# A change to a kernel

A Trainium2 kernel in Tile for eight cores. Each change is traced through the code before it is run; then its result is given, and at the end why.

## The inputs

From the reference program:

~~~python
D_MODEL = 1024
BATCH = 1
SEQ = 256
DEPTH = 2
PLE_DIM = 256
D_FF = 2816
DA_QK_DIM = 64
DA_V_DIM = 2 * DA_QK_DIM
DA_HEADS = (D_MODEL // 2) // DA_V_DIM
DA_WIDTH = DA_HEADS * DA_V_DIM
SSM_GROUP = 16
SSM_WIDTH = D_MODEL // 4
SSM_GROUPS = SSM_WIDTH // SSM_GROUP
SSM_STATE = 64
SA_HEAD_DIM = 64
SA_WIDTH = D_MODEL // 4
SA_HEADS = SA_WIDTH // SA_HEAD_DIM
IDX_HEADS = 8
IDX_DIM = 32
TOPK_MAX = 256
REL_BUCKETS = 32
REL_MAX_DIST = 128
N_ATT_HEADS = DA_HEADS + SA_HEADS
Q_BLOCK = 128
D_MIX = DA_WIDTH + SSM_WIDTH + SA_WIDTH
ALPHA = (2 * DEPTH) ** 0.25
BETA = (8 * DEPTH) ** -0.25
LN_EPS = 1e-5
IN_SIZES = (DA_HEADS * 2 * DA_QK_DIM, DA_HEADS * 2 * DA_QK_DIM, DA_HEADS * DA_V_DIM,
            SSM_WIDTH,
            SA_HEADS * SA_HEAD_DIM, SA_HEAD_DIM, SA_HEAD_DIM,
            IDX_HEADS * IDX_DIM, IDX_DIM, IDX_HEADS)
IN_COLS = sum(IN_SIZES)
kernel_name = "hybrid_diffattn_s5_dsa_macaron_deepnorm"
~~~

The reference program's inputs, by name, type and shape, before any split over the cores:

~~~text
x: bfloat16 [1, 256, 1024]
p: bfloat16 [2, 1, 256, 256]
rel_bias: bfloat16 [32, 8]
ffn1_w_gate: bfloat16 [2, 1024, 2816]
ffn1_w_up: bfloat16 [2, 1024, 2816]
ffn1_w_down: bfloat16 [2, 2816, 1024]
ln1_g: bfloat16 [2, 1024]
ln1_b: bfloat16 [2, 1024]
w_in: bfloat16 [2, 1024, 2472]
w_o: bfloat16 [2, 1024, 1024]
da_lam_q1: bfloat16 [2, 64]
da_lam_k1: bfloat16 [2, 64]
da_lam_q2: bfloat16 [2, 64]
da_lam_k2: bfloat16 [2, 64]
da_subln_g: bfloat16 [2, 128]
ssm_lam_re: bfloat16 [2, 16, 64]
ssm_lam_im: bfloat16 [2, 16, 64]
ssm_log_dt: bfloat16 [2, 16]
ssm_b_re: bfloat16 [2, 16, 64, 16]
ssm_b_im: bfloat16 [2, 16, 64, 16]
ssm_c_re: bfloat16 [2, 16, 16, 64]
ssm_c_im: bfloat16 [2, 16, 16, 64]
ssm_d: bfloat16 [2, 256]
ssm_w_glu: bfloat16 [2, 256, 256]
ln2_g: bfloat16 [2, 1024]
ln2_b: bfloat16 [2, 1024]
ffn2_w_gate: bfloat16 [2, 1024, 2816]
ffn2_w_up: bfloat16 [2, 1024, 2816]
ffn2_w_down: bfloat16 [2, 2816, 1024]
ple_w_proj: bfloat16 [2, 256, 1024]
ple_w_gate: bfloat16 [2, 1024, 1024]
ln3_g: bfloat16 [2, 1024]
ln3_b: bfloat16 [2, 1024]
~~~

## The kernel

This version passes the check below. Parts that the changes do not touch are left out, as marked.

~~~python
import math
import ml_dtypes
import numpy as np
from concourse import bass, mybir
BF = mybir.dt.bfloat16
F32 = mybir.dt.float32
AF = mybir.ActivationFunctionType
ALU = mybir.AluOpType
AX = mybir.AxisListType
GROUPS = [list(range(8))]
MESH = ("core_a", "core_b", "hbm")
DEPTH, D, SEQ, FS, OWN = 2, 1024, 256, 352, 32
ALPHA = (2 * DEPTH) ** 0.25
EPS = 1e-5
BIG = 1e30
HT = [(0, 128), (128, 128), (256, 96)]
TWO_PI = 6.283185
def input_shard_spec():
    col = (None, None, MESH)
    row = (None, MESH, None)
    return {
        "ffn1_w_gate": col, "ffn1_w_up": col, "ffn1_w_down": row,
        "ffn2_w_gate": col, "ffn2_w_up": col, "ffn2_w_down": row,
        "ple_w_proj": col, "ple_w_gate": col,
        "ssm_lam_re": row, "ssm_lam_im": row, "ssm_log_dt": (None, MESH),
        "ssm_b_re": (None, MESH, None, None), "ssm_b_im": (None, MESH, None, None),
        "ssm_c_re": (None, MESH, None, None), "ssm_c_im": (None, MESH, None, None),
        "ssm_d": (None, MESH),
    }
def _bucket(n):
    if n < 16:
        return n
    v = 16 + int(np.float32(np.log(np.float32(n) / np.float32(16))) / np.float32(math.log(8.0)) * np.float32(16))
    return min(v, 31)
# ... lines 35 to 57 left out
def kernel(tc, ins, outs):
# ... lines 59 to 62 left out
    with ExitStack() as st:
        E = st.enter_context
        cp = E(tc.sbuf_pool(name="cp", bufs=1))
        wp = E(tc.sbuf_pool(name="wp", bufs=1))
        ap_ = E(tc.sbuf_pool(name="act", bufs=1))
        dp = E(tc.tile_pool(name="dp", bufs=1, space=bass.MemoryType.DRAM))
        psA = E(tc.psum_pool(name="psA", bufs=8))
        ET = mybir.EngineType
        E(tc.manual_schedule(engines={ET.PE, ET.Activation, ET.DVE, ET.SP, ET.Pool}))
        T = nc.tensor
        V = nc.vector
        S = nc.scalar
        P = nc.gpsimd
        LD = nc.sync
        def big(name="pa"):
            return psA.tile([128, 512], F32, name="pa")
        def small(dt=F32):
            return psA.tile([128, 512 if dt == F32 else 1024], dt, name="pa")
        SYNC = mybir.DependencyInfo(mybir.DependencyClass.Sync, mybir.DependencyReason.DATA)
        def after(inst, anchor):
            tc.add_manual_dep(inst.ins, anchor.ins.name, SYNC, reason="pacing")
        junk = cp.tile([128, 8], F32, name="junk")
        V.memset(junk[:], 0.0)
        onec = cp.tile([128, 1], F32, name="onec")
        V.memset(onec[:], 1.0)
        mhalf = cp.tile([128, 1], F32, name="mhalf")
        V.memset(mhalf[:], -0.5)
        wrm = cp.tile([128, 512], BF, name="wrm")
        V.memset(wrm[:], 0.0)
        S.activation(junk[:, 0:1], junk[:, 1:2], AF.Exp)
        cst = cp.tile([128, 1152], BF, name="cst")
        kc = nc.inline_tensor(_constants(), name="kernel_consts")
        xt = cp.tile([128, 2, D], BF, name="xt")
# ... lines 96 to 99 left out
        sp16 = cp.tile([128, 3, 2], BF, name="sp16")
        def load_rates():
            for i, n in enumerate(["ssm_lam_re", "ssm_lam_im"]):
                LD.dma_start(out=sp16[:, i, :], in_=ins[n].rearrange("l g p -> (g p) l"), allow_slow_non_contiguous=True)
            ldt = ins["ssm_log_dt"]
            for g in range(2):
                LD.dma_start(out=sp16[64 * g:64 * g + 64, 2, :],
                             in_=bass.AP(ldt.tensor, ldt.offset + g, [[0, 64], [2, 2]]), allow_slow_non_contiguous=True)
        ident = cst[:, 0:128]
# ... lines 109 to 113 left out
        W = {}
        def make_loads(l):
            w = ins["w_in"][l].rearrange("(k p) f -> p k f", p=128)
            L = {}
            def add(key, name, shape, us, parts):
                def mk(i, part):
                    def go():
                        if (key, l) not in W or i == 0:
                            W[(key, l)] = wp.tile(shape, BF, name=name)
                        return part(W[(key, l)])
                    return go
                L[key] = [(mk(i, p), us) for i, p in enumerate(parts)]
# ... lines 126 to 162 left out
        def enqueue(l, items):
            queue.extend((l, k, i) for k, i in items)
        def issue(anchor):
            l, k, i = queue.pop(0)
            go, us = loads[l][k][i]
            d = go()
            if anchor is not None:
                after(d, anchor)
            return us
        credit = [0.0]
        def pump(anchor, us):
            credit[0] += us
            while queue and credit[0] > 0:
                credit[0] -= issue(anchor)
            if not queue:
                credit[0] = 0.0
        def enqueue_mix(l):
            enqueue(l, whole(l, "wsa") + whole(l, "wuk") + whole(l, "wkv") + whole(l, "wq")
                    + whole(l, "p16") + whole(l, "pp16") + whole(l, "wgl") + whole(l, "wo"))
        gate_anchor = [None]
        def wait_for(l, *keys):
            while any(q[0] == l and q[1] in keys for q in queue):
                issue(gate_anchor[0])
        enqueue(0, ffn_order(1))
        for i in range(7):
            issue(None)
            if i == 1:
                load_rates()
        LD.dma_start(out=cst[:, 128:1152], in_=kc[:, 128:1152])
        enqueue_mix(0)
        tio = cp.tile([128, 256], F32, name="tio")
        P.iota(tio[:], pattern=[[1, 256]], base=0, channel_multiplier=0, allow_small_or_imprecise_dtypes=True)
        for _ in range(4):
            issue(None)
        tab = cp.tile([33, 10], BF, name="tab")
        V.memset(tab[:], 0.0)
        V.memset(tab[32:33, :], 1.0)
        P.dma_start(out=tab[0:32, 0:8], in_=ins["rel_bias"])
        lamv = cp.tile([2, 4, 64], BF, name="lamv")
        for i, n in enumerate(["da_lam_q1", "da_lam_k1", "da_lam_q2", "da_lam_k2"]):
            P.dma_start(out=lamv[:, i], in_=ins[n])
        bb16 = cp.tile([128, 2, 2, 16], BF, name="bb16")
        for i, n in enumerate(["ssm_b_re", "ssm_b_im"]):
            P.dma_start(out=bb16[:, :, i, :], in_=ins[n].rearrange("l g p c -> (g p) l c"))
        cc16 = cp.tile([32, 2, 2, 64], BF, name="cc16")
        for i, n in enumerate(["ssm_c_re", "ssm_c_im"]):
            P.dma_start(out=cc16[:, :, i, :], in_=ins[n].rearrange("l g c p -> (g c) l p"))
        dsk16 = cp.tile([32, 2], BF, name="dsk16")
        P.dma_start(out=dsk16[:], in_=ins["ssm_d"].rearrange("l c -> c l"), allow_slow_non_contiguous=True)
        lnraw = cp.tile([128, 128], BF, name="lnraw")
# ... lines 213 to 215 left out
        subg = cp.tile([128, 2, 128], F32, name="subg")
        subr = cp.tile([128, 2, 128], BF, name="subr")
        sg = ins["da_subln_g"]
        P.dma_start(out=subr[:], in_=bass.AP(sg.tensor, sg.offset, [[0, 128], [128, 2], [1, 128]]))
        vpid = V.partition_id()
        def warm(rhs, n):
            pw = small()
            for _ in range(n):
                T.matmul(pw[:], lhsT=rhs[:, 0:128], rhs=rhs, start=True, stop=True)
        warm(wrm[:], 9)
        xg0 = [cp.tile([128, 8, 4, 32], BF, name=f"xg0{i}") for i in range(2)]
        for tt in range(2):
            for a in range(2):
# ... lines 229 to 233 left out
                if a == 0:
                    V.tensor_copy(ov, iv)
                else:
                    S.activation(ov, iv, AF.Copy)
        sp = cp.tile([128, 3, 2], F32, name="sp")
        V.tensor_copy(sp[:], sp16[:])
        lr, li_ = sp[:, 0, :], sp[:, 1, :]
        dt = cp.tile([128, 2], F32, name="dt")
        S.activation(dt[:], sp[:, 2, :], AF.Exp)
        lrd = cp.tile([128, 2], F32, name="lrd")
        V.tensor_tensor(lrd[:], lr, dt[:], ALU.mult)
        mag = cp.tile([128, 2], F32, name="mag")
        S.activation(mag[:], lrd[:], AF.Exp)
        S.activation(junk[:, 0:1], mag[:, 0:1], AF.Silu, scale=0.0)
        MAGIC = 12582912.0
        def frac_neg(o, i, tmp):
            V.tensor_scalar(tmp, i, MAGIC, None, ALU.add)
            V.tensor_scalar(tmp, tmp, MAGIC, None, ALU.subtract)
            V.tensor_tensor(o, tmp, i, ALU.subtract)
        cyc = cp.tile([128, 2], F32, name="cyc")
        V.tensor_tensor(cyc[:], li_, dt[:], ALU.mult)
        V.tensor_scalar(cyc[:], cyc[:], 1.0 / (2 * math.pi), None, ALU.mult)
        tmp2 = cp.tile([128, 2], F32, name="tmp2")
        fr = cp.tile([128, 2], F32, name="fr")
        frac_neg(fr[:], cyc[:], tmp2[:])
        V.tensor_scalar(fr[:], fr[:], -1.0, None, ALU.mult)
        cosT, sinT, magT, cosB, sinB = {}, {}, {}, {}, {}
        def prep_angles(l):
            ph = ap_.tile([128, 2, 256], F32, name="ee")
            V.tensor_scalar(ph[:, 0], tio[:], fr[:, l:l + 1], None, ALU.mult)
            V.tensor_scalar(ph[:, 1], ph[:, 0], 0.25, None, ALU.add)
            tm = ap_.tile([128, 2, 256], F32, name="bus")
            nf = ap_.tile([128, 2, 256], F32, name="r1")
            frac_neg(nf[:], ph[:], tm[:])
            sc = cp.tile([128, 2, 256], F32, name=f"sc{l}")
            S.activation(sc[:], nf[:], AF.Sin, scale=-TWO_PI)
            sinT[l] = sc[:, 0]
            cosT[l] = sc[:, 1]
            return sc
        def prep_rot(l, sc):
            mt = cp.tile([128, 256], F32, name=f"mt{l}")
            P.tensor_scalar(mt[:], tio[:], 0.0, mag[:, l:l + 1], ALU.mult, ALU.add)
            magT[l] = mt
            scb = cp.tile([128, 2, 256], BF, name=f"scb{l}")
            V.tensor_copy(scb[:], sc[:])
            sinB[l] = scb[:, 0]
            cosB[l] = scb[:, 1]
        sc0 = prep_angles(0)
        res0 = cp.tile([128, 8, 32], F32, name="res0")
        params = dict(bbT={}, cT={})
        def prep_ln():
            for a in range(2):
                V.tensor_copy(res0[:, 4 * a:4 * a + 4, :].unsqueeze(1), xg0[a][:, bass.ds(vpid, 1), :, :])
            pl = small(BF)
            T.transpose(pl[:, 0:128], lnraw[:], ident)
            lnp = cp.tile([128, 128], F32, name="lnp")
            V.tensor_copy(lnp[:], pl[:, 0:128])
            params["lnp"] = lnp
            pb = small()
            T.matmul(pb[0:10, :], lhsT=tab[:], rhs=onehot, start=True, stop=True)
            rev = cp.tile([10, 512], BF, name="rev")
            V.tensor_copy(rev[:], pb[0:10, :])
            rev_d = dp.tile([10, 512], BF, name="rev_d")
            LD.dma_start(out=rev_d[:], in_=rev[:])
            prep_rot(0, sc0)
            prep_ssm(0)
            params["rev_d"] = rev_d
        def load_ub():
            rev_d = params["rev_d"]
            ub = cp.tile([128, 3, 480], BF, name="ub")
            rd = rev_d[:]
            LD.dma_start(out=ub[0:64, 2, :], in_=bass.AP(rd.tensor, rd.offset + 31 + 4096, [[512, 2], [-1, 32], [1, 480]]))
            for i in range(2):
                LD.dma_start(out=ub[:, i, :], in_=bass.AP(rd.tensor, rd.offset + 31 + i * 2048, [[512, 4], [-1, 32], [1, 480]]))
            params["ub"] = ub
        lng = lambda i, l: params["lnp"][:, 16 * i + 8 * l:16 * i + 8 * l + 8]
        def prep_ssm(l):
            if l == 0:
                gm = cp.tile([32, 2], F32, name="gm")
# ... lines 313 to 317 left out
            q = cp.tile([128, 10], F32, name=f"q{l}")
# ... lines 319 to 331 left out
            bd = cp.tile([128, 2, 32], BF, name=f"bd{l}")
            P.memset(bd[:], 0.0)
            t16 = cp.tile([128, 4, 16], F32, name=f"t16{l}")
# ... lines 335 to 344 left out
            cb = cp.tile([32, 2, 2, 64], BF, name=f"cb{l}")
# ... lines 346 to 348 left out
        def prep_io(l):
            pt = small(BF)
            for i in range(2):
                T.transpose(pt[0:32, 128 * i:128 * i + 128], params[("bd", l)][:, i, :], ident)
            pt2 = small(BF)
            for i in range(2):
                T.transpose(pt2[:, 32 * i:32 * i + 32], params[("cb", l)][:, i].rearrange("p g d -> p (g d)"), cst[0:32, 0:32])
            bt = cp.tile([32, 2, 128], BF, name=f"bt{l}")
            V.tensor_copy(bt[:].rearrange("p a b -> p (a b)"), pt[0:32, 0:256])
            params["bbT"][l] = bt
            ct_ = cp.tile([128, 3, 32], BF, name=f"ct{l}")
            V.tensor_copy(ct_[:, 0], pt2[:, 0:32])
            V.tensor_scalar(ct_[:, 1:3].rearrange("p a b -> p (a b)"), pt2[:, 0:64], -1.0, None, ALU.mult)
            params["cT"][l] = ct_
        def prep_mix():
            ub = params["ub"]
            lamp = cp.tile([2, 2, 64], F32, name="lamp")
            V.tensor_tensor(lamp[:, 0], lamv[:, 0], lamv[:, 1], ALU.mult)
            V.tensor_tensor(lamp[:, 1], lamv[:, 2], lamv[:, 3], ALU.mult)
            lams = cp.tile([2, 2], F32, name="lams")
            V.tensor_reduce(lams[:], lamp[:], AX.X, ALU.add)
            lame = cp.tile([2, 2], F32, name="lame")
            S.activation(lame[:], lams[:], AF.Exp)
            dsk = cp.tile([32, 2], F32, name="dsk")
            V.tensor_copy(dsk[:], dsk16[:])
            dgs = cp.tile([32, 2, 32], BF, name="dgs")
            for l in range(2):
                V.tensor_scalar(dgs[:, l], cst[0:32, 0:32], dsk[:, l:l + 1], None, ALU.mult)
            prep_io(0)
            for l in range(2):
                li = 0.8 - 0.6 * math.exp(-0.3 * l)
                S.activation(subg[:, l], subr[:, l], AF.Copy, scale=(1.0 - li) * math.sqrt(128.0))
            lamr = cp.tile([2, 1], F32, name="lamr")
            lsel = cp.tile([2, 2], F32, name="lsel")
            V.tensor_tensor(lamr[:], lame[:, 0:1], lame[:, 1:2], ALU.subtract)
            V.tensor_copy(lsel[:], cst[0:2, 0:2])
            lo = cp.tile([2, 128], F32, name="lo")
            V.memset(lo[:], 1.0)
            V.tensor_scalar(lsel[:], lsel[:], lamr[:], None, ALU.mult)
            pb = small()
            T.matmul(pb[:, 0:2], lhsT=lo[:], rhs=lsel[:], start=True, stop=True)
            lam = cp.tile([128, 2], F32, name="lam")
            for l in range(2):
                li = 0.8 - 0.6 * math.exp(-0.3 * l)
                V.tensor_scalar(lam[:, l:l + 1], pb[:, l:l + 1], -1.0, -li, ALU.mult, ALU.add)
            nb = cp.tile([128, 2, 256], BF, name="nb")
            nbm = cp.tile([32, 256], BF, name="nbm")
            V.tensor_copy(nbm[:], ub[0:32, 2, bass.ds(224 - 32 * vpid, 256)])
            V.tensor_copy(nb[:], ub[:, 0:2, bass.ds(224 - 32 * vpid, 256)])
            params.update(dgs=dgs, lam=lam, nb=nb, nbm=nbm)
        def prep_ple(l):
            wait_for(l, "p16", "pp16")
            p16, pp16 = W[("p16", l)], W[("pp16", l)]
            pt = small(BF)
            for tt in range(2):
                for c in range(2):
                    T.transpose(pt[:, (2 * c + tt) * 128:(2 * c + tt + 1) * 128],
                                p16[:, tt, 128 * c:128 * c + 128], ident)
            pT = ap_.tile([128, 2, 256], BF, name="pT")
            S.activation(pT[:].rearrange("p a b -> p (a b)"), pt[:, 0:512], AF.Copy)
            return pT, pp16
        def ple_proj(pT, pp16):
            pj = small()
            for c in range(2):
                T.matmul(pj[:, 0:256], lhsT=pp16[:, c, :], rhs=pT[:, c, :], start=c == 0, stop=c == 1)
            pjs = cp.tile([128, 256], F32, name="pjs")
            S.activation(pjs[:], pj[:, 0:256], AF.Copy, scale=0.5)
            return pjs
        def exchange(send, recv, gather):
            pat = dict(repeat="R p j t -> S p R j t") if gather else dict(rearrange="R p S j t -> S p R j t")
            with tc.collective(replica_groups=GROUPS, shared_outs=[r[:] for r in recv], sems=len(send)) as cc:
                for i, (s, r) in enumerate(zip(send, recv)):
                    cc.remote_dma_broadcast_einops(r[:], s[:], remote_sem=cc.sems[i], **pat)
                    cc.wait_inc(cc.sems[i], 16, acquire=[r[:]])
        def ffn(xg, n, l, ple=None, post=None, fast=True):
# ... lines 424 to 427 left out
            sA = ap_.tile([128, 8, nA, 32], BF, name=f"sA{nA}")
            sB = ap_.tile([128, 8, 4, 32], BF, name="sB")
            hs = ap_.tile([128, 3, 256], BF, name="hs")
            pg = [[small() for _ in range(2)] for _ in range(3)]
            sils = [ap_.tile([128, 256], F32, name=f"sil{i}") for i in range(3)]
# ... lines 433 to 444 left out
            if ple is not None:
# ... lines 446 to 449 left out
                th = ap_.tile([128, 256], F32, name="th")
                S.activation(th[:], pz[:, 0:256], AF.Tanh, scale=0.5)
            pys = [small() for _ in range(2)]
            def down(j, i0, i1):
                for i in range(i0, i1):
                    s = HT[i][1]
                    mm = T.matmul(pys[j][:, 0:256], lhsT=wd[0:s, i, 128 * j:128 * j + 128], rhs=hs[0:s, i, :],
                                  start=i == 0, stop=i == 2)
                return mm
            def evac(j):
                dst = (sA if j < 4 else sB)[:, :, j % 4, :]
                src = pys[j][:, 0:256].rearrange("p (s t) -> p s t", s=8)
                if j % 2 == 0:
                    S.activation(dst, src, AF.Copy)
                else:
                    V.tensor_copy(dst, src)
# ... lines 466 to 480 left out
            rA = ap_.tile([128, 8, nA, 32], BF, name=f"rA{nA}")
            rB = ap_.tile([128, 8, 4, 32], BF, name="rB")
            exchange([sA, sB], [rA, rB], False)
            S.activation(junk[:, 1:2], junk[:, 3:4], AF.Sqrt, scale=0.0, bias=onec[:])
            if post is not None:
                post()
            zs = []
            for a, r in enumerate((rA, rB)):
                z = small()
                zv = z[:, 0:128].rearrange("p (j t) -> p j t", j=4)
                for s in range(8):
                    mm = T.matmul(zv, lhsT=ident, rhs=r[:, s, 0:4, :], start=s == 0, stop=(s == 7 and ple is None))
                if ple is not None:
                    T.matmul(zv, lhsT=ident, rhs=rA[:, 4 * a:4 * a + 4, 4, :], start=False, stop=True)
                zs.append(zv)
                if a == 0:
                    pump(mm, 3.2)
                    warm(wrm[:], 3)
            return zs
        def ln(zs, res, i, l, nxt, last=False, scaled=False):
            zf = ap_.tile([128, 8, 32], F32, name="zf")
            zb = ap_.tile([128, 8, 32], BF, name="zb")
            sq = ap_.tile([128, 8, 32], BF, name="sq")
            pm, pq = small(), small()
            for a in range(2):
                h = slice(4 * a, 4 * a + 4)
                if scaled:
                    V.tensor_tensor(zf[:, h], res[:, h], zs[a], ALU.add)
                else:
                    V.scalar_tensor_tensor(zf[:, h], res[:, h], ALPHA, zs[a], ALU.mult, ALU.add)
                S.activation(sq[:, h], zf[:, h], AF.Square)
                V.tensor_copy(zb[:, h], zf[:, h])
                for k in range(4 * a, 4 * a + 4):
                    T.matmul(pm[:, 0:32], lhsT=ones_d, rhs=zb[:, k, :], start=k == 0, stop=k == 7)
                for k in range(4 * a, 4 * a + 4):
                    T.matmul(pq[:, 0:32], lhsT=ones_d, rhs=sq[:, k, :], start=k == 0, stop=k == 7)
            m2 = ap_.tile([128, 32], F32, name="m2")
            mean = pm[:, 0:32]
            S.activation(m2[:], pm[:, 0:32], AF.Square)
            var = ap_.tile([128, 32], F32, name="var")
            V.scalar_tensor_tensor(var[:], pq[:, 0:32], EPS, m2[:], ALU.add, ALU.subtract)
            rs = ap_.tile([128, 32], F32, name="rs")
            S.activation(var[:], var[:], AF.Sqrt)
            bc = lambda v: v.unsqueeze(1).broadcast_to([128, 4, 32])
            gb = lambda v, h: v[:, h].unsqueeze(2).broadcast_to([128, 4, 32])
            g, b = lng(2 * i, l), lng(2 * i + 1, l)
            zc = ap_.tile([128, 8, 32], F32, name="zc")
            xn = ap_.tile([128, 8, 32], F32, name="xn")
            xa = [ap_.tile([128, 4, 32], BF, name=f"xa{a}") for a in range(2)]
            h0, h1 = slice(0, 4), slice(4, 8)
            V.tensor_tensor(zc[:, h0], zf[:, h0], bc(mean), ALU.subtract)
            V.tensor_tensor(zc[:, h1], zf[:, h1], bc(mean), ALU.subtract)
            V.tensor_tensor(zc[:, h0], zc[:, h0], gb(g, h0), ALU.mult)
            P.tensor_tensor(zc[:, h1], zc[:, h1], gb(g, h1), ALU.mult)
            V.reciprocal(rs[:], var[:])
            V.tensor_tensor(xn[:, h0], zc[:, h0], bc(rs[:]), ALU.mult)
            V.tensor_tensor(xa[0][:], xn[:, h0], gb(b, h0), ALU.add)
            V.tensor_tensor(xn[:, h1], zc[:, h1], bc(rs[:]), ALU.mult)
            gate_anchor[0] = V.tensor_tensor(xa[1][:], xn[:, h1], gb(b, h1), ALU.add)
            if last:
                return xa, None, None
            warm(wrm[:], 9 if nxt == AF.Exp else 13)
            xg = [ap_.tile([128, 8, 4, 32], BF, name=f"xg{a}") for a in range(2)]
            exchange(xa, xg, True)
            S.activation(junk[:, 1:2], var[:, 0:1], nxt, scale=0.0)
            resn = ap_.tile([128, 8, 32], F32, name="resn")
            V.tensor_tensor(resn[:], xn[:], b.unsqueeze(2).broadcast_to([128, 8, 32]), ALU.add)
            return xa, xg, resn
        def mixer(l, xa, xg, res):
            dgs, nlam, nb, nbm, bbT, cT = (params[k] for k in ("dgs", "lam", "nb", "nbm", "bbT", "cT"))
            own = lambda k: xa[k // 4][:, k % 4, :]
            allx = lambda k: xg[k // 4][:, :, k % 4, :]
            boost = 2.0 if l == 0 else 1.2
            wsa, wuk, wkv = W[("wsa", l)], W[("wuk", l)], W[("wkv", l)]
            pqi = small()
            for h in range(8):
# ... lines 557 to 559 left out
            qix = ap_.tile([64, 256], BF, name="qix")
            V.tensor_copy(qix[32:64, :], pqi[32:64, 0:256])
            pu = small()
            for a in range(2):
                for k in range(4 * a, 4 * a + 4):
                    mm = T.matmul(pu[:, 0:256], lhsT=wuk[:, k, :], rhs=allx(k), start=k == 0, stop=k == 7)
                pump(mm, 0.8 * boost)
            uk = ap_.tile([128, 256], BF, name="uk")
            S.activation(uk[:], pu[:, 0:256], AF.Copy)
            u16 = uk[0:32, :]
            pw = small()
            for k in range(8):
                for hh in range(4):
                    T.matmul(pw[32 * hh:32 * hh + 32, 0:2], lhsT=own(k),
                             rhs=wsa[:, k, 672:680].rearrange("p (j h) -> p h j", j=2)[:, hh, :],
                             start=k == 0, stop=k == 7, tile_position=(0, 32 * hh), skip_group_check=True)
            wi = ap_.tile([128, 2], F32, name="wi")
            V.tensor_scalar(wi[:], pw[:, 0:2], 0.0625, None, ALU.mult)
            wsel = ap_.tile([128, 2, 32], BF, name="wsel")
# ... lines 579 to 581 left out
            def keys(k0, k1):
                for k in range(k0, k1):
                    mm = T.matmul(pkl[0:64, 0:256], lhsT=wkv[:, k, 0:64], rhs=allx(k), start=k == 0, stop=k == 7)
                return mm
            keys(0, 2)
            rel = ap_.tile([128, 2, 256], BF, name="rel")
            pis = [small(), small()]
            for j in range(2):
                T.matmul(pis[j][:, 0:256], lhsT=qix[32:64, 128 * j:128 * j + 128], rhs=uk[32:64, :],
                         start=True, stop=True, tile_position=(32, 0))
            S.activation(rel[:, 0], pis[0][:, 0:256], AF.Relu)
            V.tensor_scalar(rel[:, 1], pis[1][:, 0:256], 0.0, None, ALU.max)
            pbu = big()
            for i in range(2):
                T.matmul(pbu[:, 256 * i:256 * i + 256], lhsT=bbT[l][:, i, :], rhs=u16, start=True, stop=True)
            bus = ap_.tile([128, 2, 256], BF, name="bus16")
            S.activation(bus[:].rearrange("p a b -> p (a b)"), pbu[:], AF.Copy)
            keys(2, 5)
            ptk = small()
            for j in range(2):
                T.matmul(ptk[0:32, 0:256], lhsT=wsel[:, j], rhs=rel[:, j], start=j == 0, stop=j == 1)
            mm = keys(5, 8)
            ksd = ap_.tile([64, 1, 256], BF, name="ksd")
            S.activation(ksd[:, 0], pkl[0:64, 0:256], AF.Copy)
            pump(mm, boost)
            pvl = small()
            for tt in range(2):
                for k in range(8):
                    for r in range(4):
                        mm = T.matmul(pvl[32 * r:32 * r + 32, 128 * tt:128 * tt + 128], lhsT=xg[k // 4][:, 4 * tt + r, k % 4, :],
                                      rhs=wkv[:, k, 64:192], start=k == 0, stop=k == 7, tile_position=(0, 32 * r),
                                      skip_group_check=True)
            pump(mm, boost)
            vsd = ap_.tile([128, 2, 64], BF, name="vsd")
            vsh = ap_.tile([128, 2, 64], BF, name="vsh")
            pvv = pvl[:, 0:256].rearrange("p (a b) -> p a b", a=2)
            S.activation(vsd[:], pvv[:, :, 0:64], AF.Copy)
            S.activation(vsh[:], pvv[:, :, 64:128], AF.Copy)
            ka = ap_.tile([64, 8, 1, 256], BF, name="ka")
            va = ap_.tile([128, 8, 2, 64], BF, name="va")
            exchange([ksd, vsd], [ka, va], True)
            work = [ap_.tile([32, 256], F32, name=f"work{i}") for i in range(2)]
            def top8(i, fill=None, fill2=None):
                m8 = ap_.tile([32, 8], F32, name=f"m8{i % 2}")
                V.max(m8[:], work[i % 2][:])
                if fill is not None:
                    fill()
                V.match_replace(work[(i + 1) % 2][:], m8[:], work[i % 2][:], -3e38)
                if fill2 is not None:
                    fill2()
            bcs = lambda a: a.unsqueeze(1).broadcast_to([128, 2, 256])
            r1 = ap_.tile([128, 2, 256], BF, name="r1b")
            r2 = ap_.tile([128, 2, 256], BF, name="r2b")
            wri = ap_.tile([128, 2, 256], BF, name="wri")
            zz = ap_.tile([128, 2, 256], BF, name="zz")
            o1 = ap_.tile([128, 2, 256], BF, name="o1")
            o2 = ap_.tile([128, 2, 256], BF, name="o2")
            scan = lambda i: V.tensor_tensor_scan(zz[:, i], magT[l][:], wri[:, i], 0.0, ALU.mult, ALU.add)
            V.tensor_tensor(work[0][:], ptk[0:32, 0:256], nbm[:], ALU.subtract)
            top8(0, lambda: V.tensor_tensor(r1[:], bus[:], bcs(cosB[l]), ALU.mult),
                 lambda: V.tensor_tensor(r2[:], bus[:], bcs(sinB[l]), ALU.mult))
            top8(1, lambda: V.tensor_tensor(wri[:, 0], r1[:, 0], r2[:, 1], ALU.add),
                 lambda: V.tensor_tensor(wri[:, 1], r1[:, 1], r2[:, 0], ALU.subtract))
            top8(2, lambda: scan(0), lambda: scan(1))
            P.tensor_tensor(o1[:], zz[:], bcs(cosB[l]), ALU.mult)
            top8(3, lambda: V.tensor_tensor(o2[:], zz[:], bcs(sinB[l]), ALU.mult))
            wait_for(l, "wq")
            wq = W[("wq", l)]
            pq = small()
# ... lines 651 to 653 left out
            qd = ap_.tile([64, 2, 128], BF, name="qd")
            for b in range(2):
                S.activation(qd[:, b], pq[64 * b:64 * b + 64, 0:128], AF.Copy, scale=-0.125)
            pqs = small()
            for h in range(4):
# ... lines 659 to 661 left out
            qs = ap_.tile([128, 128], BF, name="qs")
            S.activation(qs[64:128, :], pqs[64:128, 0:128], AF.Copy, scale=-0.125)
            psc = [small(), small()]
            for c in range(2):
                T.matmul(psc[c][:, 0:256], lhsT=ident, rhs=nb[:, 0, :], start=True, stop=False, skip_group_check=True)
                for h in range(4):
                    mm = T.matmul(psc[c][32 * h:32 * h + 32, 0:256], lhsT=qd[:, c, 32 * h:32 * h + 32],
                                  rhs=ka[:, 2 * h + c, 0, :], start=False, stop=True, tile_position=(0, 32 * h), skip_group_check=True)
            pump(mm, 1.5 * boost)
            ps2 = small()
            T.matmul(ps2[:, 0:256], lhsT=ident, rhs=nb[:, 1, :], start=True, stop=False, skip_group_check=True)
            for h in range(4):
                mm = T.matmul(ps2[32 * h:32 * h + 32, 0:256], lhsT=qs[64:128, 32 * h:32 * h + 32], rhs=uk[64:128, :],
                              start=False, stop=False, tile_position=(64, 32 * h), skip_group_check=True)
            pump(mm, boost)
            ple_t, ple_p = prep_ple(l)
            py = small()
            T.matmul(py[0:32, 0:256], lhsT=dgs[:, l], rhs=u16, start=True, stop=False)
            seq = [(1, o2[:, 1]), (2, o2[:, 0]), (0, o1[:, 0]), (2, o1[:, 1])]
            for i, (c, r) in enumerate(seq):
                mm = T.matmul(py[0:32, 0:256], lhsT=cT[l][:, c, :], rhs=r, start=False, stop=i == 3)
            pump(mm, 1.5 * boost)
            y = py[0:32, 0:256]
            mn = ap_.tile([128, 2], F32, name="mn")
            sm = ap_.tile([128, 2], F32, name="sm")
            ee = ap_.tile([128, 2, 256], F32, name="ee")
            y2 = ap_.tile([32, 256], F32, name="y2")
            ysd = ap_.tile([32, 8, 1, 32], BF, name="ysd")
            def least(c):
                V.tensor_reduce(mn[:, c:c + 1], psc[c][:, 0:256], AX.X, ALU.min)
            def expo(c):
                S.activation(ee[:, c], psc[c][:, 0:256], AF.Exp, scale=-1.0, bias=mn[:, c:c + 1],
                             accum_out=sm[:, c:c + 1])
            rc = ap_.tile([128, 2], F32, name="rc")
            aa = ap_.tile([128, 256], BF, name="aa")
            top8(4, lambda: least(0), lambda: least(1))
            expo(0)
            expo(1)
            def norm0():
                V.reciprocal(rc[:], sm[:])
                V.tensor_tensor(rc[:, 1:2], rc[:, 1:2], nlam[:, l:l + 1], ALU.mult)
            S.activation(y2[:], y, AF.Square, scale=math.sqrt(0.044715))
            top8(5, None, norm0)
            S.activation(ee[:, 0], ee[:, 0], AF.Copy, scale=rc[:, 0:1])
            top8(6, lambda: V.scalar_tensor_tensor(y2[:], y2[:], 1.0, y, ALU.add, ALU.mult),
                 lambda: V.scalar_tensor_tensor(aa[:], ee[:, 1], rc[:, 1:2], ee[:, 0], ALU.mult, ALU.add))
            S.activation(y2[:], y2[:], AF.Tanh, scale=math.sqrt(2.0 / math.pi))
            top8(7, lambda: V.scalar_tensor_tensor(ysd[:].rearrange("p a b c -> p (a b c)"), y2[:], 1.0, y, ALU.add, ALU.mult))
            yrv = ap_.tile([32, 8, 1, 32], BF, name="yrv")
            exchange([ysd], [yrv], False)
            pen = ap_.tile([32, 256], BF, name="pen")
            V.tensor_scalar(pen[:], work[0][:], -2e38, BIG, ALU.is_gt, ALU.mult)
            pat = small(BF)
            for c in range(2):
                T.transpose(pat[:, 128 * c:128 * c + 128], aa[:, 128 * c:128 * c + 128], ident)
            aT = ap_.tile([128, 2, 128], BF, name="aT")
            S.activation(aT[:].rearrange("p a b -> p (a b)"), pat[:, 0:256], AF.Copy)
            po = small()
            for h in range(4):
                for c in range(2):
                    mm = T.matmul(po[32 * h:32 * h + 32, 0:128], lhsT=aT[:, c, 32 * h:32 * h + 32],
                                  rhs=va[:, 2 * h:2 * h + 2, c, :], start=c == 0, stop=c == 1,
                                  tile_position=(0, 32 * h), skip_group_check=True)
            pump(mm, 1.2)
            osq = ap_.tile([128, 128], BF, name="osq")
            ms = ap_.tile([128, 1], F32, name="ms")
            S.activation(osq[:], po[:, 0:128], AF.Square, accum_out=ms[:])
            ors = ap_.tile([128, 1], F32, name="ors")
            V.tensor_scalar(ms[:], ms[:], 128.0 * EPS, None, ALU.add)
            P.tensor_tensor(ors[:], ms[:], mhalf[:], ALU.pow)
            T.matmul(ps2[:, 0:256], lhsT=tiled_i, rhs=pen[:], start=False, stop=True, skip_group_check=True)
            mn2 = ap_.tile([128, 1], F32, name="mn2")
            sm2 = ap_.tile([128, 1], F32, name="sm2")
            e2 = ap_.tile([128, 256], F32, name="e2")
            V.tensor_reduce(mn2[:], ps2[:, 0:256], AX.X, ALU.min)
            S.activation(e2[:], ps2[:, 0:256], AF.Exp, scale=-1.0, bias=mn2[:], accum_out=sm2[:])
            pyr = small()
            for s in range(8):
                T.matmul(pyr[32 * (s % 4):32 * (s % 4) + 32, 32 * (s // 4):32 * (s // 4) + 32], lhsT=cst[0:32, 1064:1096],
                         rhs=yrv[:, s, 0, :], start=True, stop=True, tile_position=(0, 32 * (s % 4)), skip_group_check=True)
            yl = ap_.tile([128, 2, 32], BF, name="yl")
            S.activation(yl[:].rearrange("p a b -> p (a b)"), pyr[:, 0:64], AF.Copy)
            yh = ap_.tile([128, 64], F32, name="yh")
            V.tensor_scalar(yh[:], pyr[:, 0:64], 0.5, None, ALU.mult)
            wait_for(l, "wgl")
            wgl = W[("wgl", l)]
            pzz = small()
            for c in range(2):
                for k in range(2):
                    T.matmul(pzz[:, 32 * c:32 * c + 32], lhsT=wgl[:, k, 128 * c:128 * c + 128], rhs=yl[:, k, :],
                             start=k == 0, stop=k == 1)
            ob = ap_.tile([128, 128], BF, name="ob")
            V.scalar_tensor_tensor(ob[:], po[:, 0:128], ors[:], subg[:, l, :], ALU.mult, ALU.mult)
            pod = small(BF)
            T.transpose(pod[:, 0:128], ob[:], ident)
            pr = ap_.tile([128, 256], BF, name="pr")
            V.reciprocal(sm2[:], sm2[:])
            V.tensor_scalar(pr[:], e2[:], sm2[:], None, ALU.mult)
            zg = ap_.tile([128, 64], F32, name="zg")
            S.activation(zg[:], pzz[:, 0:64], AF.Tanh, scale=0.5)
            oss = ap_.tile([128, 2, 32], BF, name="oss")
            P.tensor_tensor(zg[:], zg[:], yh[:], ALU.mult)
            P.tensor_tensor(oss[:].rearrange("p a b -> p (a b)"), zg[:], yh[:], ALU.add)
            oda = ap_.tile([128, 4, 32], BF, name="oda")
            V.tensor_copy(oda[:].rearrange("p a b -> p (a b)"), pod[:, 0:128])
            ppt = small(BF)
            for c in range(2):
                T.transpose(ppt[:, 128 * c:128 * c + 128], pr[:, 128 * c:128 * c + 128], ident)
            prT = ap_.tile([128, 2, 2, 2, 32], BF, name="prT")
            V.tensor_copy(prT[:].rearrange("p c a b q -> p (c a b q)"), ppt[:, 0:256])
            S.activation(junk[:, 2:3], junk[:, 3:4], AF.Sqrt, scale=0.0, bias=onec[:])
            wait_for(l, "wo")
            wo = W[("wo", l)]
            def project(z, a, chunks):
                for j in range(4):
                    for i, (k, r) in enumerate(chunks):
                        mm = T.matmul(z[:, 32 * j:32 * j + 32], lhsT=wo[:, k, 128 * (4 * a + j):128 * (4 * a + j) + 128],
                                      rhs=r, start=i == 0, stop=i == len(chunks) - 1)
                return z[:, 0:128].rearrange("p (j t) -> p j t", j=4), mm
            first = [(h, oda[:, h, :]) for h in range(4)] + [(4 + c, oss[:, c, :]) for c in range(2)]
            zr = ap_.tile([128, 8, 32], F32, name="zr")
            pos = small()
            for a in range(2):
                zd, mm = project(small(), a, first)
                h = slice(4 * a, 4 * a + 4)
                if a == 0:
# ... lines 788 to 791 left out
                    osa = ap_.tile([128, 2, 32], BF, name="osa")
# ... lines 793 to 828 left out
        fo = ap_.tile([128, 2, 128], BF, name="fo")
# ... lines 830 to 834 left out
        fg = ap_.tile([128, 8, 2, 128], BF, name="fg")
# ... lines 836 to 841 left out
~~~

## The check

Each version is built for the chip and then run in the instruction-level simulator with its race detector on. The run must end, and the outputs must be finite and agree with the reference within bounds. A version can fail by a data race, a semaphore race, a deadlock, NaN or inf, wrong values, a read of memory that it has not written, or a refusal by the build. The simulator fills memory that was never written with NaN and refuses most reads of bytes that still belong to an earlier tile. Tile gives a tile its slot at its first write; tiles of one tag take their slots in the order in which the code first writes them, while other ready work may be reordered; a deadlock over slots is found when the kernel is built.

## Change 1, to the kernel above

~~~diff
--- before.py
+++ after.py
@@ -180,6 +180,7 @@
             enqueue(l, whole(l, "wsa") + whole(l, "wuk") + whole(l, "wkv") + whole(l, "wq")
                     + whole(l, "p16") + whole(l, "pp16") + whole(l, "wgl") + whole(l, "wo"))
         gate_anchor = [None]
+        rest_anchor = [None]
         def wait_for(l, *keys):
             while any(q[0] == l and q[1] in keys for q in queue):
                 issue(gate_anchor[0])
@@ -244,6 +245,13 @@
         V.tensor_tensor(lrd[:], lr, dt[:], ALU.mult)
         mag = cp.tile([128, 2], F32, name="mag")
         S.activation(mag[:], lrd[:], AF.Exp)
+        lamp = cp.tile([2, 2, 64], F32, name="lamp")
+        V.tensor_tensor(lamp[:, 0], lamv[:, 0], lamv[:, 1], ALU.mult)
+        V.tensor_tensor(lamp[:, 1], lamv[:, 2], lamv[:, 3], ALU.mult)
+        lams = cp.tile([2, 2], F32, name="lams")
+        V.tensor_reduce(lams[:], lamp[:], AX.X, ALU.add)
+        lame = cp.tile([2, 2], F32, name="lame")
+        S.activation(lame[:], lams[:], AF.Exp)
         S.activation(junk[:, 0:1], mag[:, 0:1], AF.Silu, scale=0.0)
         MAGIC = 12582912.0
         def frac_neg(o, i, tmp):
@@ -279,6 +287,13 @@
             sinB[l] = scb[:, 0]
             cosB[l] = scb[:, 1]
         sc0 = prep_angles(0)
+        lamr = cp.tile([2, 1], F32, name="lamr")
+        lsel = cp.tile([2, 2], F32, name="lsel")
+        V.tensor_tensor(lamr[:], lame[:, 0:1], lame[:, 1:2], ALU.subtract)
+        V.tensor_copy(lsel[:], cst[0:2, 0:2])
+        lo = cp.tile([2, 128], F32, name="lo")
+        V.memset(lo[:], 1.0)
+        V.tensor_scalar(lsel[:], lsel[:], lamr[:], None, ALU.mult)
         res0 = cp.tile([128, 8, 32], F32, name="res0")
         params = dict(bbT={}, cT={})
         def prep_ln():
@@ -286,6 +301,12 @@
                 V.tensor_copy(res0[:, 4 * a:4 * a + 4, :].unsqueeze(1), xg0[a][:, bass.ds(vpid, 1), :, :])
             pl = small(BF)
             T.transpose(pl[:, 0:128], lnraw[:], ident)
+            pb = small()
+            T.matmul(pb[:, 0:2], lhsT=lo[:], rhs=lsel[:], start=True, stop=True)
+            lam = params["lam"] = cp.tile([128, 2], F32, name="lam")
+            for l in range(2):
+                li = 0.8 - 0.6 * math.exp(-0.3 * l)
+                V.tensor_scalar(lam[:, l:l + 1], pb[:, l:l + 1], -1.0, -li, ALU.mult, ALU.add)
             lnp = cp.tile([128, 128], F32, name="lnp")
             V.tensor_copy(lnp[:], pl[:, 0:128])
             params["lnp"] = lnp
@@ -362,13 +383,6 @@
             params["cT"][l] = ct_
         def prep_mix():
             ub = params["ub"]
-            lamp = cp.tile([2, 2, 64], F32, name="lamp")
-            V.tensor_tensor(lamp[:, 0], lamv[:, 0], lamv[:, 1], ALU.mult)
-            V.tensor_tensor(lamp[:, 1], lamv[:, 2], lamv[:, 3], ALU.mult)
-            lams = cp.tile([2, 2], F32, name="lams")
-            V.tensor_reduce(lams[:], lamp[:], AX.X, ALU.add)
-            lame = cp.tile([2, 2], F32, name="lame")
-            S.activation(lame[:], lams[:], AF.Exp)
             dsk = cp.tile([32, 2], F32, name="dsk")
             V.tensor_copy(dsk[:], dsk16[:])
             dgs = cp.tile([32, 2, 32], BF, name="dgs")
@@ -378,24 +392,11 @@
             for l in range(2):
                 li = 0.8 - 0.6 * math.exp(-0.3 * l)
                 S.activation(subg[:, l], subr[:, l], AF.Copy, scale=(1.0 - li) * math.sqrt(128.0))
-            lamr = cp.tile([2, 1], F32, name="lamr")
-            lsel = cp.tile([2, 2], F32, name="lsel")
-            V.tensor_tensor(lamr[:], lame[:, 0:1], lame[:, 1:2], ALU.subtract)
-            V.tensor_copy(lsel[:], cst[0:2, 0:2])
-            lo = cp.tile([2, 128], F32, name="lo")
-            V.memset(lo[:], 1.0)
-            V.tensor_scalar(lsel[:], lsel[:], lamr[:], None, ALU.mult)
-            pb = small()
-            T.matmul(pb[:, 0:2], lhsT=lo[:], rhs=lsel[:], start=True, stop=True)
-            lam = cp.tile([128, 2], F32, name="lam")
-            for l in range(2):
-                li = 0.8 - 0.6 * math.exp(-0.3 * l)
-                V.tensor_scalar(lam[:, l:l + 1], pb[:, l:l + 1], -1.0, -li, ALU.mult, ALU.add)
             nb = cp.tile([128, 2, 256], BF, name="nb")
             nbm = cp.tile([32, 256], BF, name="nbm")
             V.tensor_copy(nbm[:], ub[0:32, 2, bass.ds(224 - 32 * vpid, 256)])
             V.tensor_copy(nb[:], ub[:, 0:2, bass.ds(224 - 32 * vpid, 256)])
-            params.update(dgs=dgs, lam=lam, nb=nb, nbm=nbm)
+            params.update(dgs=dgs, nb=nb, nbm=nbm)
         def prep_ple(l):
             wait_for(l, "p16", "pp16")
             p16, pp16 = W[("p16", l)], W[("pp16", l)]
@@ -495,7 +496,7 @@
                 zs.append(zv)
                 if a == 0:
                     pump(mm, 3.2)
-                    warm(wrm[:], 3)
+                    warm(wrm[:], 0 if l == 0 and n == 1 else 3)
             return zs
         def ln(zs, res, i, l, nxt, last=False, scaled=False):
             zf = ap_.tile([128, 8, 32], F32, name="zf")
@@ -544,13 +545,13 @@
             exchange(xa, xg, True)
             S.activation(junk[:, 1:2], var[:, 0:1], nxt, scale=0.0)
             resn = ap_.tile([128, 8, 32], F32, name="resn")
-            V.tensor_tensor(resn[:], xn[:], b.unsqueeze(2).broadcast_to([128, 8, 32]), ALU.add)
+            rest_anchor[0] = V.tensor_tensor(resn[:], xn[:], b.unsqueeze(2).broadcast_to([128, 8, 32]), ALU.add)
             return xa, xg, resn
         def mixer(l, xa, xg, res):
             dgs, nlam, nb, nbm, bbT, cT = (params[k] for k in ("dgs", "lam", "nb", "nbm", "bbT", "cT"))
             own = lambda k: xa[k // 4][:, k % 4, :]
             allx = lambda k: xg[k // 4][:, :, k % 4, :]
-            boost = 2.0 if l == 0 else 1.2
+            pump(rest_anchor[0], 3.0)
             wsa, wuk, wkv = W[("wsa", l)], W[("wuk", l)], W[("wkv", l)]
             pqi = small()
             for h in range(8):
@@ -563,7 +564,6 @@
             for a in range(2):
                 for k in range(4 * a, 4 * a + 4):
                     mm = T.matmul(pu[:, 0:256], lhsT=wuk[:, k, :], rhs=allx(k), start=k == 0, stop=k == 7)
-                pump(mm, 0.8 * boost)
             uk = ap_.tile([128, 256], BF, name="uk")
             S.activation(uk[:], pu[:, 0:256], AF.Copy)
             u16 = uk[0:32, :]
@@ -603,7 +603,6 @@
             mm = keys(5, 8)
             ksd = ap_.tile([64, 1, 256], BF, name="ksd")
             S.activation(ksd[:, 0], pkl[0:64, 0:256], AF.Copy)
-            pump(mm, boost)
             pvl = small()
             for tt in range(2):
                 for k in range(8):
@@ -611,12 +610,11 @@
                         mm = T.matmul(pvl[32 * r:32 * r + 32, 128 * tt:128 * tt + 128], lhsT=xg[k // 4][:, 4 * tt + r, k % 4, :],
                                       rhs=wkv[:, k, 64:192], start=k == 0, stop=k == 7, tile_position=(0, 32 * r),
                                       skip_group_check=True)
-            pump(mm, boost)
             vsd = ap_.tile([128, 2, 64], BF, name="vsd")
             vsh = ap_.tile([128, 2, 64], BF, name="vsh")
             pvv = pvl[:, 0:256].rearrange("p (a b) -> p a b", a=2)
             S.activation(vsd[:], pvv[:, :, 0:64], AF.Copy)
-            S.activation(vsh[:], pvv[:, :, 64:128], AF.Copy)
+            pump(S.activation(vsh[:], pvv[:, :, 64:128], AF.Copy), 3.6)
             ka = ap_.tile([64, 8, 1, 256], BF, name="ka")
             va = ap_.tile([128, 8, 2, 64], BF, name="va")
             exchange([ksd, vsd], [ka, va], True)
@@ -643,7 +641,8 @@
             top8(1, lambda: V.tensor_tensor(wri[:, 0], r1[:, 0], r2[:, 1], ALU.add),
                  lambda: V.tensor_tensor(wri[:, 1], r1[:, 1], r2[:, 0], ALU.subtract))
             top8(2, lambda: scan(0), lambda: scan(1))
-            P.tensor_tensor(o1[:], zz[:], bcs(cosB[l]), ALU.mult)
+            for i in range(2):
+                P.tensor_tensor(o1[:, i], zz[:, i], cosB[l], ALU.mult)
             top8(3, lambda: V.tensor_tensor(o2[:], zz[:], bcs(sinB[l]), ALU.mult))
             wait_for(l, "wq")
             wq = W[("wq", l)]
@@ -667,20 +666,17 @@
                 for h in range(4):
                     mm = T.matmul(psc[c][32 * h:32 * h + 32, 0:256], lhsT=qd[:, c, 32 * h:32 * h + 32],
                                   rhs=ka[:, 2 * h + c, 0, :], start=False, stop=True, tile_position=(0, 32 * h), skip_group_check=True)
-            pump(mm, 1.5 * boost)
+            pump(mm, 2.6)
             ps2 = small()
             T.matmul(ps2[:, 0:256], lhsT=ident, rhs=nb[:, 1, :], start=True, stop=False, skip_group_check=True)
             for h in range(4):
                 mm = T.matmul(ps2[32 * h:32 * h + 32, 0:256], lhsT=qs[64:128, 32 * h:32 * h + 32], rhs=uk[64:128, :],
                               start=False, stop=False, tile_position=(64, 32 * h), skip_group_check=True)
-            pump(mm, boost)
-            ple_t, ple_p = prep_ple(l)
             py = small()
             T.matmul(py[0:32, 0:256], lhsT=dgs[:, l], rhs=u16, start=True, stop=False)
             seq = [(1, o2[:, 1]), (2, o2[:, 0]), (0, o1[:, 0]), (2, o1[:, 1])]
             for i, (c, r) in enumerate(seq):
                 mm = T.matmul(py[0:32, 0:256], lhsT=cT[l][:, c, :], rhs=r, start=False, stop=i == 3)
-            pump(mm, 1.5 * boost)
             y = py[0:32, 0:256]
             mn = ap_.tile([128, 2], F32, name="mn")
             sm = ap_.tile([128, 2], F32, name="sm")
@@ -694,19 +690,22 @@
                              accum_out=sm[:, c:c + 1])
             rc = ap_.tile([128, 2], F32, name="rc")
             aa = ap_.tile([128, 256], BF, name="aa")
-            top8(4, lambda: least(0), lambda: least(1))
+            least(0)
+            top8(4, lambda: least(1))
             expo(0)
             expo(1)
+            S.activation(y2[:], y, AF.Square, scale=math.sqrt(0.044715))
             def norm0():
                 V.reciprocal(rc[:], sm[:])
                 V.tensor_tensor(rc[:, 1:2], rc[:, 1:2], nlam[:, l:l + 1], ALU.mult)
-            S.activation(y2[:], y, AF.Square, scale=math.sqrt(0.044715))
             top8(5, None, norm0)
             S.activation(ee[:, 0], ee[:, 0], AF.Copy, scale=rc[:, 0:1])
-            top8(6, lambda: V.scalar_tensor_tensor(y2[:], y2[:], 1.0, y, ALU.add, ALU.mult),
-                 lambda: V.scalar_tensor_tensor(aa[:], ee[:, 1], rc[:, 1:2], ee[:, 0], ALU.mult, ALU.add))
+            V.scalar_tensor_tensor(y2[:], y2[:], 1.0, y, ALU.add, ALU.mult)
             S.activation(y2[:], y2[:], AF.Tanh, scale=math.sqrt(2.0 / math.pi))
-            top8(7, lambda: V.scalar_tensor_tensor(ysd[:].rearrange("p a b c -> p (a b c)"), y2[:], 1.0, y, ALU.add, ALU.mult))
+            ple_t, ple_p = prep_ple(l)
+            top8(6, lambda: V.scalar_tensor_tensor(aa[:], ee[:, 1], rc[:, 1:2], ee[:, 0], ALU.mult, ALU.add),
+                 lambda: V.scalar_tensor_tensor(ysd[:].rearrange("p a b c -> p (a b c)"), y2[:], 1.0, y, ALU.add, ALU.mult))
+            top8(7)
             yrv = ap_.tile([32, 8, 1, 32], BF, name="yrv")
             exchange([ysd], [yrv], False)
             pen = ap_.tile([32, 256], BF, name="pen")
@@ -722,7 +721,6 @@
                     mm = T.matmul(po[32 * h:32 * h + 32, 0:128], lhsT=aT[:, c, 32 * h:32 * h + 32],
                                   rhs=va[:, 2 * h:2 * h + 2, c, :], start=c == 0, stop=c == 1,
                                   tile_position=(0, 32 * h), skip_group_check=True)
-            pump(mm, 1.2)
             osq = ap_.tile([128, 128], BF, name="osq")
             ms = ap_.tile([128, 1], F32, name="ms")
             S.activation(osq[:], po[:, 0:128], AF.Square, accum_out=ms[:])
@@ -734,15 +732,21 @@
             sm2 = ap_.tile([128, 1], F32, name="sm2")
             e2 = ap_.tile([128, 256], F32, name="e2")
             V.tensor_reduce(mn2[:], ps2[:, 0:256], AX.X, ALU.min)
+            ob = ap_.tile([128, 128], BF, name="ob")
+            V.scalar_tensor_tensor(ob[:], po[:, 0:128], ors[:], subg[:, l, :], ALU.mult, ALU.mult)
+            pod = small(BF)
+            T.transpose(pod[:, 0:128], ob[:], ident)
+            oda = ap_.tile([128, 4, 32], BF, name="oda")
+            V.tensor_copy(oda[:].rearrange("p a b -> p (a b)"), pod[:, 0:128])
             S.activation(e2[:], ps2[:, 0:256], AF.Exp, scale=-1.0, bias=mn2[:], accum_out=sm2[:])
             pyr = small()
             for s in range(8):
                 T.matmul(pyr[32 * (s % 4):32 * (s % 4) + 32, 32 * (s // 4):32 * (s // 4) + 32], lhsT=cst[0:32, 1064:1096],
                          rhs=yrv[:, s, 0, :], start=True, stop=True, tile_position=(0, 32 * (s % 4)), skip_group_check=True)
             yl = ap_.tile([128, 2, 32], BF, name="yl")
-            S.activation(yl[:].rearrange("p a b -> p (a b)"), pyr[:, 0:64], AF.Copy)
+            pump(S.activation(yl[:].rearrange("p a b -> p (a b)"), pyr[:, 0:64], AF.Copy), 3.0)
             yh = ap_.tile([128, 64], F32, name="yh")
-            V.tensor_scalar(yh[:], pyr[:, 0:64], 0.5, None, ALU.mult)
+            S.activation(yh[:], pyr[:, 0:64], AF.Copy, scale=0.5)
             wait_for(l, "wgl")
             wgl = W[("wgl", l)]
             pzz = small()
@@ -750,10 +754,6 @@
                 for k in range(2):
                     T.matmul(pzz[:, 32 * c:32 * c + 32], lhsT=wgl[:, k, 128 * c:128 * c + 128], rhs=yl[:, k, :],
                              start=k == 0, stop=k == 1)
-            ob = ap_.tile([128, 128], BF, name="ob")
-            V.scalar_tensor_tensor(ob[:], po[:, 0:128], ors[:], subg[:, l, :], ALU.mult, ALU.mult)
-            pod = small(BF)
-            T.transpose(pod[:, 0:128], ob[:], ident)
             pr = ap_.tile([128, 256], BF, name="pr")
             V.reciprocal(sm2[:], sm2[:])
             V.tensor_scalar(pr[:], e2[:], sm2[:], None, ALU.mult)
@@ -762,8 +762,6 @@
             oss = ap_.tile([128, 2, 32], BF, name="oss")
             P.tensor_tensor(zg[:], zg[:], yh[:], ALU.mult)
             P.tensor_tensor(oss[:].rearrange("p a b -> p (a b)"), zg[:], yh[:], ALU.add)
-            oda = ap_.tile([128, 4, 32], BF, name="oda")
-            V.tensor_copy(oda[:].rearrange("p a b -> p (a b)"), pod[:, 0:128])
             ppt = small(BF)
             for c in range(2):
                 T.transpose(ppt[:, 128 * c:128 * c + 128], pr[:, 128 * c:128 * c + 128], ident)
~~~

### Trace

**1. Hunks, in order.**
- `rest_anchor = [None]`: Python only.
- `lamp`, `lams`, `lame` move from `prep_mix` to just after `mag` (pool `cp`).
- `lamr`, `lsel`, `lo` move to just after `prep_angles(0)` (pool `cp`).
- The `[128, 2]` product and `lam` move into `prep_ln`, with one more "pa" PSUM tile there. The same code leaves `prep_mix`, and `lam=lam` leaves `params.update`.
- `warm(wrm[:], 0 ...)` for l=0, n=1.
- `rest_anchor[0]` is set in `ln`. The printed mixer pumps are now 3.0 at the start, 3.6 on `vsh`, 2.6 after `psc` and 3.0 on `yl`.
- `o1` becomes two Pool operations.
- `prep_ple` moves below the Tanh, and `least`, `y2`, `aa`, `ysd` are redistributed among the `top8` rounds.
- `ob`, `pod`, `oda` move above `e2`, and `yh` moves to ScalarE.

**2. Are the moved lambda inputs written?** `lamv[:, i]` for i = 0..3 is loaded by `P.dma_start(out=lamv[:, i], ...)`, ahead of the new reads in code order, so Tile carries the DMA wait to VectorE. Could the wait cycle back? Before those DMAs, Pool holds the iota and the `tab[0:32, 0:8]` load, whose VectorE memsets are issued earlier. Nothing ahead of them needs a later VectorE result. `lame` uses Exp before the Silu preload on `junk`, and `lamr` reads it afterwards. `lsel` copies `cst[0:2, 0:2]`. The printed load covers only columns 128:1152, so columns 0:128 are written in left-out lines, and their place is not visible. The `ident` transpose in `prep_ln` reads the same columns.

**3. Is `params["lam"]` there for the mixer?** `params` is created before `prep_ln` is defined. `prep_ln` assigns `lam = params["lam"] = cp.tile(...)` and fills both columns in `for l in range(2)`. For l=0, `li` = 0.2; for l=1, `li` = 0.8 − 0.6·e^(−0.3) ≈ 0.3555, as before. The mixer takes `"lam"` from `params`. `prep_mix` uses `params["ub"]`, which comes from `load_ub`, which reads the `params["rev_d"]` set by `prep_ln`. So `prep_ln` runs before `prep_mix`, and the name exists. The local `l` does not disturb `prep_rot(0, sc0)` or `prep_ssm(0)`, which use literals.

**4. PSUM slots in `prep_ln`.** PE order is now: transpose to `pl`, fp32 matmul to the first `pb`, then the `onehot` matmul to the second `pb`. VectorE order: two `lam` operations, the `lnp` copy, the `rev` copy. The `lam` operations come before the `lnp` copy that frees `pl`, so two slots must be free at once where one sufficed. Can the pool of eight lack two? If the call is the `post` hook, every `pys` tile was evacuated into `sA`/`sB` before the exchange, and `z` tiles come later. Even beside six open `pg` tiles, 6 + 2 = 8. The second `pb` may wait for `pl` or the first `pb`, both released by VectorE work that precedes the `rev` copy. The exact call site is left out, but no printed pattern starves it.

**5. `warm(wrm[:], 0)`.** `pw = small()` is created, but `range(0)` issues no matmul. A slot is given at first write, so this tile takes no bank and nothing waits on it. The other `ffn` calls still pass 3.

**6. Anchors and loads.** `pump(rest_anchor[0], 3.0)` runs after an `ln` that returned `xg`, so the anchor is a real VectorE add that needs only `xn` and `lnp`. SP may stall on it without a cycle. Next come loads behind `vsh`; `wait_for(l, "wq")` then queues any remaining `wq` part behind them. `vsh` needs `pvl`, hence `wkv` and `xg`, not `wq`. Then 2.6 behind the last `psc` matmul: `wq` is already issued by then. `prep_ple` may issue `p16` behind that; `psc` does not need `p16`. Finally 3.0 behind `yl`: `yl` needs `yrv`, while `wgl` is first needed by `pzz`, after `yl`. No load waits on its own consumer.

**7. Does any weight lose its load?** For l=0 the old mixer pumps sum to 1.6+1.6+2+2+3+2+3+1.2 = 16.4; for l=1 to 0.96·2+1.2+1.2+1.8+1.2+1.8+1.2 = 10.32. The new printed sum is 12.2 for both. `wq`, `p16`, `pp16`, `wgl` and `wo` have `wait_for` before use, so the lower sum at l=0 only delays them. `wsa`, `wuk`, `wkv` have no printed `wait_for` in the mixer. Could a late part of `wkv` now be missed? Before `wkv` is first read in `keys`, the old printed pumps gave 3.2 (l=0) or 1.92 (l=1), and the new one gives 3.0. A loss would need a part sitting in that 0.2 at l=0. For l=1, the smaller sum in mixer 0 leaves more work for the pumps and waits that follow. Those lines and the part costs are left out, so this remains an unseen residue rather than a finding.

**8. `o1` split.** `P.tensor_tensor(o1[:, i], zz[:, i], cosB[l], ALU.mult)` has three `[128, 256]` SBUF operands, legal for Pool. Both halves are written, for i = 0 and 1; each scan writes its own `zz[:, i]`. The `seq` matmuls read `o1[:, 0]` and `o1[:, 1]`.

**9. The top-8 rounds.** Rounds 0 to 7 are still eight. Round 4 has fill `least(1)` and no second fill; round 5 has `None, norm0`; round 6 has `aa` and `ysd`; round 7 has neither. `top8(7)` reads `work[1]` and writes `work[0]`, which `pen` reads. `least(0)` precedes round 4 and `expo(0)`.

VectorE/ScalarE chain: `least(0)`, max 4, `least(1)`, replace 4 against `expo(0)`, `expo(1)`, Square. `norm0` waits on both `sm` columns; `expo(1)` needs only `least(1)`. VectorE's `y2` operation needs Square, and Square needs `py`. PE reaches `py` once `o1` and `o2` exist, both produced from rounds 2 and 3. Tanh follows, then `prep_ple`'s `pT` copy on ScalarE, which waits on PE transposes and `p16`. Does `ysd` wait behind the `pT` copy? No: Tanh is earlier on that queue. `aa` uses `ee[:, 0]` after its ScalarE scaling and `rc` after `norm0`.

**10. PSUM in the mixer.** When `pt` of `prep_ple` is first written, `psc` (2), `ps2` and `py` are open: five with `pt`. `pq` and `pqs` were released by ScalarE copies feeding `qd` and `qs`, which the scores needed. `pat` and `po` make seven even if none were freed; `psc` ends at `expo`, and `py` at `ysd`. `pod` and `pyr` then find free slots.

**11. `ob`/`oda` move.** PE: pen matmul into `ps2`, transpose to `pod`, `pyr`. VectorE: `mn2`, `ob`, `oda`. `mn2` needs the pen matmul; `ob` needs `ors` from Pool and `po`; `pod` needs `ob`; `oda` needs `pod`. This line is acyclic. `ob` reads one PSUM tensor, with `ors` and `subg` in SBUF, within the rule of the Trainium skill's PSUM page that a VectorE instruction takes at most one PSUM tensor input.

`yh` on ScalarE reads `pyr` with Copy and scale 0.5, giving the same values. Pool then reads `yh` from SBUF, so Pool never touches PSUM. `e2` still has its own `mn2` bias and `sm2` accumulator.

**12. Weighing.** No printed step yields a fault. The riskiest new access is the `lam` path in `prep_ln`, which holds two banks at once; it closes on the eight-slot pool and on `lam = params["lam"] = cp.tile(...)` running before any mixer. The remaining doubt is pacing: whether left-out lines fully issue `wsa`, `wuk` and `wkv` before the mixer. The forecast is a pass.

Verdict before the run: it passes the check (chance of passing: 86 in 100).

### Result

The version passed the check.

## Why change 1 passed

A near version read memory that it had not written, or went out of bounds:

~~~text
concourse.bass_interp.WorkerFailure: Worker process crashed during simulation: 1 (exit code 1), 2 (exit code 1), 3 (exit code 1), 4 (exit code 1), 5 (exit code 1), 6 (exit code 1), 7 (exit code 1), 8 (exit code 1)
Worker 1 raised RuntimeError: Attempt to read data for sbuf tensor o2_787 (id: 109) accessed memory that's uninitialized
(The other workers' errors are in this exception's `raised`, and on stderr.)
~~~

From that version to this one:

~~~diff
--- before.py
+++ after.py
@@ -644,4 +644,5 @@
             for i in range(2):
                 P.tensor_tensor(o1[:, i], zz[:, i], cosB[l], ALU.mult)
+            top8(3, lambda: V.tensor_tensor(o2[:], zz[:], bcs(sinB[l]), ALU.mult))
             wait_for(l, "wq")
             wq = W[("wq", l)]
@@ -690,5 +691,5 @@
             rc = ap_.tile([128, 2], F32, name="rc")
             aa = ap_.tile([128, 256], BF, name="aa")
-            top8(3, lambda: V.tensor_tensor(o2[:], zz[:], bcs(sinB[l]), ALU.mult), lambda: least(0))
+            least(0)
             top8(4, lambda: least(1))
             expo(0)
~~~

What broke in the near version was the order of `o2`. In the passing version `top8(3, lambda: V.tensor_tensor(o2[:], zz[:], bcs(sinB[l]), ALU.mult))` stands just after the `o1` loop. That is ahead of the `seq` matmuls, which take `o2[:, 1]` and `o2[:, 0]` as `rhs`. Tile tracks dependencies from the order in which the code issues instructions, so PE waits for the VectorE product.

The near version moved that same `top8(3, ...)` call down to where `rc` and `aa` are made, after `seq` had been issued. The matmul on `o2[:, 1]` then came before any write of `o2`, so there was no earlier write to depend on. The message names `o2_787` as uninitialized. It does not name the reading instruction; the likely one is the first `seq` matmul, `(1, o2[:, 1])`.

Restoring the call also leaves `least(0)` standing alone before `top8(4, lambda: least(1))`. Round 3 still writes `work[0]` before round 4 reads it, and `expo(0)` still follows `least(0)`.

The rule that a version fails by a read of memory that it has not written comes from the check; the order of write and read comes from the code.

On a chip. No chip run of this version is shown, and a pass in the simulator leaves that open.

The trace in hindsight. The forecast was right. Step 9 decided it, with "PE reaches `py` once `o1` and `o2` exist, both produced from rounds 2 and 3", but it did not quote the `top8(3, ...)` line or set its place against the `seq` reads, so the near version's risk was closed only briefly.

The recounts hold: for the printed pumps, 16.4 and 10.32 for the old sums, 12.2 for the new, and 5 open tiles when `pt` is first written.

Steps 2, 4 and 7 rested partly on left-out lines. For this build and run, the pass settles that `cst` columns 0:128, the slots in `prep_ln` and the `wsa`, `wuk`, `wkv` loads cause no failure.

To carry over. When work passed as a fill to the `top8` rounds is moved, check that each tile the fill writes is still issued before the first matmul that reads it, here `o2` before `seq`.
